# A change to a kernel

A Trainium2 kernel in raw Bass. Each change is traced through the code before it is run; then its result is given, and at the end why.

## The inputs

From the reference program:

~~~python
D_MODEL = 1024
BATCH = 1
SEQ = 512
DEPTH = 2
N_BRANCH = 4
BRANCH_WIDTH = D_MODEL // 2
POOL_WINDOWS = (2, 4, 8, 16)
POOL_GROUPS = len(POOL_WINDOWS)
POOL_GROUP_DIM = BRANCH_WIDTH // POOL_GROUPS
HGRN_HEAD_DIM = 128
HGRN_HEADS = BRANCH_WIDTH // HGRN_HEAD_DIM
HGRN_CHUNK = 64
GMLP_CHUNK = 128
GMLP_GROUPS = 4
GMLP_GROUP_DIM = BRANCH_WIDTH // GMLP_GROUPS
FOX_HEAD_DIM = 128
FOX_HEADS = BRANCH_WIDTH // FOX_HEAD_DIM
FOX_BLOCK = 128
N_IN = BRANCH_WIDTH * (1 + 4 + 2 + 3) + FOX_HEADS
PEER_HEADS = 8
PEER_N_KEYS = 128
PEER_N_EXPERTS = PEER_N_KEYS * PEER_N_KEYS
PEER_TOPK = 16
PEER_QUERY_DIM = 256
PEER_HALF = PEER_QUERY_DIM // 2
PEER_BLOCK = 128
ALPHA = (2.0 * DEPTH) ** 0.25
BETA = (8.0 * DEPTH) ** -0.25
LN_EPS = 1e-5
RMS_EPS = 1e-6
NEG_BIG = -1e30
kernel_name = "hybrid_pool_hgrn2_gmlp_fox_peer_deepnorm"
_drawn_inputs = setup_inputs
def setup_inputs(seed: int = 0) -> dict:
    key = jax.random.key(seed)
    ks = jax.random.split(key, 24)
    f32 = jnp.float32
    L, D, W = DEPTH, D_MODEL, BRANCH_WIDTH
    def nrm(k, shape, scale):
        return jax.random.normal(k, shape, f32) * scale
    return {
        "x": nrm(ks[0], (BATCH, SEQ, D), 1.0),
        "w_in": nrm(ks[1], (L, D, N_IN), D ** -0.5),
        "b_fox_f": nrm(ks[2], (L, FOX_HEADS), 0.1),
        "pool_w": nrm(ks[3], (L, POOL_GROUPS, POOL_GROUP_DIM, POOL_GROUP_DIM), POOL_GROUP_DIM ** -0.5),
        "pool_scale": 1.0 + nrm(ks[4], (L, W), 0.02),
        "hgrn_lb_logits": nrm(ks[5], (L, W), 0.1),
        "hgrn_norm_g": 1.0 + nrm(ks[6], (L, HGRN_HEAD_DIM), 0.02),
        "gmlp_ln_g": 1.0 + nrm(ks[7], (L, W), 0.02),
        "gmlp_ln_b": nrm(ks[8], (L, W), 0.02),
        "gmlp_ws": nrm(ks[9], (L, GMLP_GROUPS, GMLP_CHUNK, GMLP_CHUNK), 0.02),
        "gmlp_bs": 1.0 + nrm(ks[10], (L, GMLP_GROUPS, GMLP_CHUNK), 0.01),
        "w_gate": nrm(ks[11], (L, D, N_BRANCH * D), D ** -0.5),
        "b_gate": nrm(ks[12], (L, N_BRANCH * D), 0.02),
        "w_branch": nrm(ks[13], (L, N_BRANCH, W, D), BETA * W ** -0.5),
        "w_out": nrm(ks[14], (L, D, D), BETA * D ** -0.5),
        "ln1_g": 1.0 + nrm(ks[15], (L, D), 0.02),
        "ln1_b": nrm(ks[16], (L, D), 0.02),
        "peer_wq": nrm(ks[17], (L, D, PEER_HEADS * PEER_QUERY_DIM), D ** -0.5),
        "peer_keys": nrm(ks[18], (L, 2, PEER_HEADS, PEER_N_KEYS, PEER_HALF), PEER_HALF ** -0.5),
        "peer_u": nrm(ks[19], (L, PEER_N_EXPERTS, D), D ** -0.5),
        "peer_v": nrm(ks[20], (L, PEER_N_EXPERTS, D), BETA),
        "ln2_g": 1.0 + nrm(ks[21], (L, D), 0.02),
        "ln2_b": nrm(ks[22], (L, D), 0.02),
    }
def setup_inputs(seed=0):
    import zlib
    import numpy as np
    out = dict(_drawn_inputs(seed))
    spreads = {}
    factors = {'b_fox_f': 3.092,
     'pool_scale': 3.573,
     'hgrn_lb_logits': 8.0,
     'hgrn_norm_g': 4.133,
     'gmlp_ln_g': 29.332,
     'gmlp_ln_b': 29.96,
     'gmlp_bs': 14.59,
     'b_gate': 4.354}
    for name, (base, spread) in spreads.items():
        noise = np.random.default_rng([zlib.crc32(name.encode()), seed]).standard_normal(out[name].shape)
        drawn = base * np.exp(spread * noise) if base else spread * noise
        out[name] = __import__('jax').numpy.asarray(drawn.astype(out[name].dtype))
    for name, factor in factors.items():
        out[name] = (out[name] * factor).astype(out[name].dtype)
    return out
~~~

## The kernel

This version passes the check below. Parts that the changes do not touch are left out, as marked.

~~~python
import math
from contextlib import ExitStack
import concourse.bass as bass
from concourse import mybir
F32 = mybir.dt.float32
F32R = mybir.dt.float32r
U32 = mybir.dt.uint32
ALU = mybir.AluOpType
ACT = mybir.ActivationFunctionType
AX = mybir.AxisListType.X
ds = bass.ds
P = 128
D_MODEL = 1024
SEQ = 512
DEPTH = 2
KT = D_MODEL // P
NT = SEQ // P
# ... lines 18 to 26 left out
RMS_EPS = 1e-6
NEG_BIG = -1e30
LOWEST = -3.0e38
FOX_SCALE = float(P) ** -0.5
LEVELS = (64, 32, 16, 8)
# ... lines 32 to 37 stand in the diff
N_HI, N_HG, N_GV, N_FV = range(4)
W_IN_ORDER = (0, 1, 5, 7, 2, 8, 3, 4, 6, 9)
def make_link(eng, sem, start=0):
    done = [0]
    def link(ins):
        done[0] += 1
        ins.then_inc(sem, 1)
        eng.wait_ge(sem, start + done[0])
    link.done = done
    return link
def as_f32(v):
    return v.bitcast(F32)
def matmul_split(nc, out, lhsT, rhs, first, last):
    (lh, ll), (rh, rl) = lhsT, rhs
    nc.tensor.matmul(out, lh, rl, start=first, stop=False)
    nc.tensor.matmul(out, lh, rh, start=False, stop=False)
    return nc.tensor.matmul(out, ll, rh, start=False, stop=last)
def build_program(nc, a):
    with ExitStack() as whole:
        sems = {}
        def sem(name):
            if name not in sems:
                sems[name] = whole.enter_context(nc.semaphore(name))
            return sems[name]
        def sb(ctx, name, shape, dt=F32):
            return ctx.enter_context(nc.sbuf_tensor(name, shape, dt))
        bank = [whole.enter_context(nc.psum_tensor(f"bank{i}", [P, 512], F32)) for i in range(8)]
        xh = sb(whole, "xT_high", [P, KT, SEQ], F32R)
        xl = sb(whole, "xT_low", [P, KT, SEQ], F32R)
        ident = sb(whole, "ident", [P, P])
        iota_row = sb(whole, "iota_row", [P, P])
# ... lines 69 to 78 left out
        def clear(prefix=""):
            with nc.Block() as block:
                @block.gpsimd
                def _(pool):
                    for name, s in sems.items():
                        if name.startswith(prefix):
                            pool.sem_clear(s)
        def norm_stage(tag, x_tok, load_g, load_b, out_proj=None):
            x_dram = a["out"].rearrange("o (t p) d -> p (o t) d", p=P)
            with ExitStack() as ctx:
# ... lines 89 to 102 left out
                turned = sem(f"ln_turned")
# ... lines 104 to 107 left out
                w_high = sem(f"ln_w_high")
                w_low = sem(f"ln_w_low")
                if out_proj:
                    w_dram, merged = out_proj
                    w_raw = sb(ctx, "wo_raw", [P, 4, D_MODEL])
                    wh = sb(ctx, "wo_high", [P, KT, D_MODEL], F32R)
                    wl = sb(ctx, "wo_low", [P, KT, D_MODEL], F32R)
# ... lines 115 to 163 left out
                        def low(t):
                            for half in range(2):
                                dve.wait_ge(high_done, 2 * t + half + 1)
                                s = (slice(None), slice(4 * half, 4 * half + 4), slice(t * P, (t + 1) * P))
                                nc.vector.tensor_tensor(xl[s], bank[2 * (t % 2) + half][:].rearrange("p (q n) -> p q n", q=4),
                                                        as_f32(xh[s]), ALU.subtract).then_inc(low_done, 1)
# ... lines 170 to 202 left out
                        def high(t):
                            for half in range(2):
                                act.wait_ge(turned, 2 * t + half + 1)
                                nc.scalar.activation(xh[:, 4 * half:4 * half + 4, t * P:(t + 1) * P],
                                                     bank[2 * (t % 2) + half][:].rearrange("p (q n) -> p q n", q=4),
                                                     ACT.Copy).then_inc(high_done, 1)
# ... lines 209 to 310 left out
                        def high(i, b):
                            act.wait_ge(mm_done, 8 * i + 4 * b + 4)
                            for r in range(2):
                                act.wait_ge(loaded[r], 32 * i + 16 * b + 16)
                                nc.scalar.activation(wh[:, b, 4 * r:4 * r + 4, :], raw[:, r], ACT.Copy).then_inc(w_high, 1)
# ... lines 316 to 322 left out
                        def low(i, b):
                            for r in range(2):
                                dve.wait_ge(w_high, 4 * i + 2 * b + r + 1)
                                nc.vector.tensor_tensor(wl[:, b, 4 * r:4 * r + 4, :], raw[:, r], as_f32(wh[:, b, 4 * r:4 * r + 4, :]),
                                                        ALU.subtract).then_inc(w_low, 1)
# ... lines 328 to 333 left out
        with ExitStack() as ctx:
# ... lines 335 to 346 left out
            with nc.Block() as block:
                @block.sync
                def _(sp):
                    sp.dma_start(x_tok[:], a["x"].rearrange("o (t p) d -> p (o t) d", p=P)).then_inc(x_in, 16)
                    sp.dma_start(lbl[:], a["hgrn_lb_logits"]).then_inc(lb_in, 16)
                    sp.wait_ge(x_in, 16)
                    sp.dma_start(a["out"].rearrange("o (t p) d -> p (o t) d", p=P), x_tok[:]).then_inc(x_out0, 16)
                    sp.wait_ge(x_out0, 16)
# ... lines 355 to 390 left out
                def _(pe):
# ... lines 392 to 401 left out
                def _(dve):
# ... lines 403 to 434 left out
                def _(act):
                    act.wait_ge(lb_shift, 1)
                    nc.scalar.activation(lb_exp[:], lbl[:], ACT.Exp).then_inc(lb_expd, 1)
                    for n in range(2 * NT):
                        t, half = n // 2, n % 2
                        act.wait_ge(turned0, n + 1)
                        nc.scalar.activation(xh[:, 4 * half:4 * half + 4, t * P:(t + 1) * P],
                                             bank[n][:].rearrange("p (q n) -> p q n", q=4), ACT.Copy).then_inc(copied0, 1)
        with nc.Fori(0, DEPTH) as layer:
            with ExitStack() as upper:
                with ExitStack() as mix:
                    projT = sb(mix, "projT", [P, 6, 4, SEQ])
                    with ExitStack() as ctx:
                        projN = sb(ctx, "projN", [P, 4, NT, W])
                        ffT = sb(ctx, "ffT", [WT, SEQ])
                        with ExitStack() as c2:
                            w_ff = sb(c2, "w_ff", [P, KT, WT])
                            project_stage("in", lambda n: a["w_in"][layer, n], 3, projT, 2, projN, (w_ff, a["w_ff"][layer], ffT))
                        mixer_stage(nc, a, layer, sb, sem, bank, projT, projN, ffT, ident, lvl_mask, neg_mask, head_sel,
                                    pool_rc, scan_keep, one_minus_lb)
                    x_tok = upper.enter_context(nc.sbuf_tensor("x_tok", [P, NT, D_MODEL], F32, side="right"))
                    merging = ExitStack()
                    merged = merging.enter_context(nc.sbuf_tensor("merged", [P, KT, SEQ], F32, side="right"))
                    merge_stage(nc, a, layer, sb, sem, bank, projT, xh, xl, merged)
                norm_stage("ln1", x_tok, a["ln1_g"][layer].partition_broadcast(P), a["ln1_b"][layer].partition_broadcast(P),
                           out_proj=(a["w_out"][layer], merged))
                merging.close()
                with ExitStack() as ffn:
                    rowT = sb(ffn, "rowT", [P, SEQ])
                    colT = sb(ffn, "colT", [P, SEQ])
                    gateT = sb(ffn, "gateT", [P, SEQ])
                    with ExitStack() as ctx:
# ... lines 467 to 473 stand in the diff
                norm_stage("ln2", x_tok, a["ln2_g"][layer].partition_broadcast(P), a["ln2_b"][layer].partition_broadcast(P))
            clear()
def merge_stage(nc, a, layer, sb, sem, bank, projT, xh, xl, merged):
    KW = KT + WT
    with ExitStack() as ctx:
        brh = sb(ctx, "brh", [P, 2, WT, SEQ], F32R)
        brl = sb(ctx, "brl", [P, 2, WT, SEQ], F32R)
        raw = sb(ctx, "mg_raw", [P, 2, KW, P])
        wh = sb(ctx, "mg_wh", [P, 2, KW, P], F32R)
        wl = sb(ctx, "mg_wl", [P, 2, KW, P], F32R)
        b_gate = sb(ctx, "b_gate", [P, KT, 4])
        gate = sb(ctx, "gate", [P, 2, SEQ])
        prod = sb(ctx, "prod", [P, 2, SEQ])
# ... lines 487 to 489 left out
        w_high = sem("mg_w_high")
        w_low = sem("mg_w_low")
# ... lines 492 to 500 left out
        with nc.Block() as block:
            @block.sync
            def _(sp):
                sp.dma_start(b_gate[:], a["b_gate"][layer]).then_inc(bias_in, 16)
                for m in range(4):
                    def load(n, dt, b):
                        sp.wait_ge(w_low, n + 1)
                        sp.dma_start(raw[:, b], a["w_merge"][layer, m, dt]).then_inc(loaded[b], 16)
                    units(sp, m, load)
            @block.tensor
            def _(pe):
                pe.sem_inc(br_mm, 2)
                for m in range(4):
                    pe.wait_ge(br_low, m + 1)
                    def multiply(n, dt, b):
                        pe.wait_ge(gated, n + 1)
                        pe.wait_ge(w_low, n + 3)
                        for k in range(KT):
                            mm = matmul_split(nc, bank[b][:], (wh[:, b, k, :], wl[:, b, k, :]), (xh[:, k, :], xl[:, k, :]),
                                              k == 0, k == KT - 1)
                        mm.then_inc(gate_mm, 1)
                        pe.wait_ge(prods, n + 1)
                        for k in range(WT):
                            mm = matmul_split(nc, bank[2 + b][:], (wh[:, b, KT + k, :], wl[:, b, KT + k, :]),
                                              (brh[:, m % 2, k, :], brl[:, m % 2, k, :]), k == 0, k == WT - 1)
                        mm.then_inc(br_mm, 1)
                    units(pe, m, multiply)
            @block.scalar
            def _(act):
                act.sem_inc(gated, 2)
                def split_branch(m):
                    if m >= 2:
                        act.wait_ge(br_mm, KT * (m - 1) + 2)
                    nc.scalar.activation(brh[:, m % 2], projT[:, m], ACT.Copy).then_inc(br_high, 1)
                def high(n, b):
                    act.wait_ge(br_mm, n + 1)
                    act.wait_ge(loaded[b], 16 * (n // 2) + 16 if isinstance(n, int) else 8 * (n - b) + 16)
                    nc.scalar.activation(wh[:, b], raw[:, b], ACT.Copy).then_inc(w_high, 1)
# ... lines 539 to 542 left out
                for m in range(4):
                    if m < 3:
                        split_branch(m + 1)
                    def sigmoids(n, dt, b, last=False):
                        act.wait_ge(gate_mm, n + 1)
                        act.wait_ge(prods, n + 1)
                        nc.scalar.activation(gate[:, b, :], bank[b][:], ACT.Sigmoid, bias=b_gate[:, ds(dt, 1), m]).then_inc(gated, 1)
# ... lines 550 to 560 left out
            def _(dve):
                V = nc.vector
                dve.sem_inc(w_low, 2)
                dve.sem_inc(prods, 2)
                dve.sem_inc(added, 2)
                def split_branch(m):
                    dve.wait_ge(br_high, m + 1)
                    V.tensor_tensor(brl[:, m % 2], projT[:, m], as_f32(brh[:, m % 2]), ALU.subtract).then_inc(br_low, 1)
                def low(n, b):
                    dve.wait_ge(w_high, n + 1)
                    V.tensor_tensor(wl[:, b], raw[:, b], as_f32(wh[:, b]), ALU.subtract).then_inc(w_low, 1)
# ... lines 572 to 574 left out
                for m in range(4):
                    if m < 3:
                        split_branch(m + 1)
                    def products(n, dt, b, last=False):
# ... lines 579 to 581 left out
                        if m == 0:
                            V.tensor_tensor(merged[:, ds(dt, 1), :], gate[:, b:b + 1, :], bank[2 + b][:].unsqueeze(1), ALU.mult).then_inc(prods, 1)
                            V.engine_nop().then_inc(added, 1)
                        else:
                            V.tensor_tensor(prod[:, b, :], gate[:, b, :], bank[2 + b][:], ALU.mult).then_inc(prods, 1)
                            dve.wait_ge(prods, n + 3)
                            V.tensor_tensor(merged[:, ds(dt, 1), :], merged[:, ds(dt, 1), :], prod[:, b:b + 1, :], ALU.add).then_inc(added, 1)
                        if not last:
                            low(n + 2, b)
                    if m < 3:
                        units(dve, m, products)
                    else:
                        with dve.Fori(0, KT // 2 - 1) as i:
                            for b in range(2):
# ... lines 596 to 602 stand in the diff
        sc = sb(ctx, "sc", [P, N_LISTS, P])
        sc2 = sb(ctx, "sc2", [P, N_LISTS, P])
        best = sb(ctx, "best", [P, N_LISTS, K])
        best_ix = sb(ctx, "best_ix", [P, N_LISTS, K], U32)
        best_ixf = sb(ctx, "best_ixf", [P, N_LISTS, K])
        cand = sb(ctx, "cand", [P, H, K * K])
        cand2 = sb(ctx, "cand2", [P, H, K * K])
        top = sb(ctx, "top", [P, H, K])
        pos = sb(ctx, "pos", [P, H, K], U32)
# ... lines 612 to 618 stand in the diff
        total = sb(ctx, "total", [P, H])
        keys_in = sem("rt_keys_in")
        scored = sem("rt_scored")
        sc_ready = sem("rt_sc_ready")
        sc_free = sem("rt_sc_free")
        shifted = sem("rt_shifted")
        expd = sem("rt_expd")
        routed = sem("rt_routed")
# ... lines 627 to 688 stand in the diff
                    link(ins)
                    for n in range(N_LISTS):
                        V.max_index(best_ix[:, n, 0:8], best[:, n, 0:8], sc[:, n, :])
                        ins = V.match_replace(sc2[:, n, :], best[:, n, 0:8], sc[:, n, :], LOWEST)
                    link(ins)
                    V.engine_nop().then_inc(sc_free, 1)
# ... lines 695 to 702 left out
                    link(V.tensor_tensor(cand[:].rearrange("p h (i j) -> p h i j", i=K),
                                         pairs[:, :, 0, :].unsqueeze(3).to_broadcast([P, H, K, K]),
                                         pairs[:, :, 1, :].unsqueeze(2).to_broadcast([P, H, K, K]), ALU.add))
                    for h in range(H):
                        ins = V.max(top[:, h, 0:8], cand[:, h, :])
                    link(ins)
                    for h in range(H):
                        V.max_index(pos[:, h, 0:8], top[:, h, 0:8], cand[:, h, :])
                        ins = V.match_replace(cand2[:, h, :], top[:, h, 0:8], cand[:, h, :], LOWEST)
                    link(ins)
                    for h in range(H):
                        ins = V.max(top[:, h, 8:16], cand2[:, h, :])
                    link(ins)
# ... lines 716 to 721 stand in the diff
                    link(V.tensor_scalar(rank[:, 1, :], pf, K - 1, None, ALU.bitwise_and))
                    link(V.tensor_copy(rankf[:], rank[:]))
                    lists = best_ixf[:].rearrange("p (h two) k -> p h two k", two=2)
# ... lines 725 to 734 stand in the diff
                    link(V.tensor_tensor(gate[:], gate[:], total[:].unsqueeze(2).to_broadcast([P, H, K]), ALU.mult))
                    V.engine_nop().then_inc(routed, 1)
def spread_stage(nc, a, sb, sem, bank, iota_row, rowT, colT, gateT):
    STEP = 16
    with ExitStack() as ctx:
        hot_row = sb(ctx, "hot_row", [P, STEP, P])
        hot_col = sb(ctx, "hot_col", [P, STEP, P])
        cols = sb(ctx, "cols", [P, 3, STEP])
        rows = sb(ctx, "rows", [P, STEP // 2])
        stage = sb(ctx, "stage", [P, 2, P, TB])
# ... lines 745 to 750 left out
        with nc.Block() as block:
# ... lines 752 to 757 left out
            def _(pool):
                def body(n, b, q, m):
                    pool.wait_ge(spread, 4 * n + 4)
                    nc.gpsimd.tensor_copy(rows[:], rowT[:, ds(n * STEP + STEP // 2, STEP // 2)])
                    pool.drain()
                    for s in range(STEP // 2):
                        ins = nc.gpsimd.tensor_scalar(hot_row[:, STEP // 2 + s, :], iota_row[:], rows[:, s:s + 1], None, ALU.is_equal)
                        if s % 4 == 3:
                            ins.then_inc(rows_hot, 1)
                steps(pool, body)
            @block.vector
            def _(dve):
                def body(n, b, q, m):
# ... lines 771 to 773 left out
                    nc.vector.tensor_copy(cols[:, 1, :], gateT[:, ds(n * STEP, STEP)]).then_inc(chain, 1)
# ... lines 775 to 784 left out
                dve.sem_inc(cols_hot, 4)
                steps(dve, body)
            @block.tensor
            def _(pe):
                pe.sem_inc(spread, 4)
                def body(n, b, q, m):
                    for g in range(4):
# ... lines 792 to 795 left out
                        for s in range(4):
                            mm = nc.tensor.matmul(bank[g][:, s * P:(s + 1) * P], hot_row[:, 4 * g + s, :], hot_col[:, 4 * g + s, :],
                                                  start=True, stop=True)
                        mm.then_inc(spread, 1)
                steps(pe, body)
            @block.scalar
            def _(act):
                act.sem_inc(kept, 4)
                act.sem_inc(stored[0], 16)
                act.sem_inc(stored[1], 16)
                def body(n, b, q, m):
                    act.wait_ge(stored[b], 16 * m + 16)
                    for g in range(4):
                        act.wait_ge(spread, 4 * n + g + 5)
                        nc.scalar.activation(stage[:, b, :, ds(q * STEP + 4 * g, 4)],
                                             bank[g][:].rearrange("p (t c) -> p c t", t=4), ACT.Copy).then_inc(kept, 1)
                steps(act, body)
            @block.sync
            def _(sp):
                per = 4 * TB // STEP
                with sp.Fori(0, NTB // 2) as m:
                    for b in range(2):
                        sp.wait_ge(kept, (2 * m + b) * per + per + 4)
                        sp.dma_start(a["gates"][:, 2 * m + b], stage[:, b]).then_inc(stored[b], 16)
                for b in range(2):
                    sp.wait_ge(stored[b], 16 * (NTB // 2) + 16)
def experts_stage(nc, a, layer, sb, sem, bank, xh, xl, x_tok):
    V, A = nc.vector, nc.scalar.activation
    H = EC // 2
    with ExitStack() as ctx:
        ur = sb(ctx, "u_raw", [P, EC, KT, P])
        uh = sb(ctx, "u_high", [P, EC, KT, P], F32R)
        ul = sb(ctx, "u_low", [P, EC, KT, P], F32R)
        vr = sb(ctx, "v_raw", [P, EC, D_MODEL])
        vh = sb(ctx, "v_high", [P, EC, D_MODEL], F32R)
        vl = sb(ctx, "v_low", [P, EC, D_MODEL], F32R)
        G = sb(ctx, "G", [P, NTB, EC, TB])
        hid = sb(ctx, "hid", [P, EC, SEQ])
# ... lines 834 to 840 stand in the diff
        v_low = sem("ex_v_low")
        h_mm = sem("ex_h_mm")
        h_act = sem("ex_h_act")
        w_mul = sem("ex_w_mul")
        w_high = sem("ex_w_high")
        w_low = sem("ex_w_low")
# ... lines 847 to 869 stand in the diff
                pe.sem_inc(y_mm, 16)
                def hidden(n):
                    for c in range(EC):
                        pe.wait_ge(h_act, EC * n + c + 1)
                        pe.wait_ge(u_low, EC * n + c + 5)
                        for k in range(KT):
                            mm = matmul_split(nc, bank[c][:], (uh[:, c, k, :], ul[:, c, k, :]), (xh[:, k, :], xl[:, k, :]),
# ... lines 877 to 900 stand in the diff
                def split_u(n, c):
# ... lines 902 to 925 stand in the diff
                dve.sem_inc(v_low, 4)
                dve.sem_inc(w_mul, 4)
                dve.sem_inc(w_low, 4)
                dve.sem_inc(y_add, 8)
                V.tensor_scalar(x_tok[:], x_tok[:], ALPHA, None, ALU.mult).then_inc(scaled, 1)
                dve.wait_ge(scaled, 1)
# ... lines 932 to 973 stand in the diff
    NL = len(LEVELS)
    with ExitStack() as ctx:
        tmp = [sb(ctx, f"tmp{i}", [P, WT, SEQ]) for i in range(2)]
        att = sb(ctx, "att", [P, NT, WT, P])
# ... lines 978 to 1020 left out
        after = ([(("level", i), 2) for i in range(NL + 1)] + [(("keys", 0), 1)] + [(("tile", t), 1) for t in range(NT)]
                 + [(("norm", 0), 2)])
        first_step, at = {}, 0
        for part, count in after:
# ... lines 1025 to 1030 left out
        with nc.Block() as block:
            @block.sync
            def _(sp):
                for name, dst, src in (
# ... lines 1035 to 1039 left out
                    sp.dma_start(dst[:], src).then_inc(params_in[name], 16)
                sp.dma_start(bs_row[:].rearrange("p g t -> p (g t)"),
                             a["gmlp_bs"][layer].partition_broadcast(P)).then_inc(params_in["bs"], 16)
            @block.gpsimd
            def _(pool):
                nc.gpsimd.memset(fones[:], 1.0).then_inc(fones_done, 1)
                pool.wait_ge(params_in["ws"], 16)
                nc.gpsimd.affine_select(out=ws[:], in_=ws[:], compare_op=ALU.is_ge, fill=0.0, base=0,
                                        pattern=[[0, WT], [1, P]], channel_multiplier=-1).then_inc(ws_masked, 1)
# ... lines 1049 to 1060 left out
                def turn(n):
                    pe.wait_ge(fx_p, n + 1)
                    if n:
                        pe.wait_ge(fx_pt, n)
                    for j in range(n % NT + 1):
                        mm = nc.tensor.transpose(bank[6][:, j * P:(j + 1) * P], prob[:, n % 2, j * P:(j + 1) * P], ident[:])
                    mm.then_inc(fx_turned, 1)
# ... lines 1068 to 1222 left out
            def _(dve):
# ... lines 1224 to 1342 left out
                V.tensor_tensor(tmp[0][:], tmp[0][:], k, ALU.mult).then_inc(kd_x, 1)
                dve.wait_ge(kd_e, 2)
                V.tensor_tensor(q, q, cumb, ALU.mult).then_inc(qin_x, 1)
# ... lines 1346 to 1365 left out
                V.tensor_scalar(ss[:], ss[:], 1.0 / P, RMS_EPS, ALU.mult, ALU.add).then_inc(ss_ready, 1)
# ... lines 1367 to 1372 left out
                V.tensor_tensor(tmp[0][:], tmp[0][:], hg, ALU.mult).then_inc(o_normed, 1)
# ... lines 1374 to 1377 left out
def kernel(**inputs):
# ... lines 1379 to 1385 left out
    arrays = {
# ... lines 1387 to 1405 left out
        "peer_u": _layout(i["peer_u"], (L, P, NG, EC, KT, P), (0, 2, 5, 3, 4, 1)),
        "peer_v": _layout(i["peer_v"], (L, P, P, D_MODEL), (0, 1, 2, 3)),
    }
    for n in ("ln1_g", "ln1_b", "ln2_g", "ln2_b"):
        arrays[n] = np.ascontiguousarray(i[n])
# ... lines 1411 to 1416 stand in the diff
    return r.results[0]["out_dram"]
~~~

## The check

Each version is built for the chip and then run in the instruction-level simulator with its race detector on. The run must end, and the outputs must be finite and agree with the reference within bounds. A version can fail by a data race, a semaphore race, a deadlock, NaN or inf, wrong values, a read of memory that it has not written, or a refusal by the build. The simulator fills memory that was never written with NaN and refuses most reads of bytes that still belong to an earlier tile. The race detector takes semaphore waits and drains, with what follows from them, as order. Queue order serves between TensorE's matmuls and transposes, except in the row-tile case below; on another engine it does not order a compute instruction's write after an earlier compute instruction's read, whatever the distance. It also counts as data races, when nothing orders them, two engines on one PSUM bank and 32-partition quadrant, reads included; two matmuls from different row tiles of one tiling mode into one bank and quadrant; and two Pool instructions in which different Q7 cores both read or both write the same 16 partitions, the cores being counted from each operand's start partition. A wait on an engine's compute instruction covers its earlier compute instructions. Most reads of SBUF or PSUM bytes last written under another tensor's name are refused, padding included.

## Change 1, to the kernel above

~~~diff
--- before.py
+++ after.py
@@ -32,6 +32,9 @@
 DIAG = 8
 EC = 4
 NG = P // EC
+AHEAD_ROUTE = 2 * NT
+NG_AHEAD = AHEAD_ROUTE
+NG_FULL = NG - NG_AHEAD
 TB = 64
 NTB = SEQ // TB
 T_POOL, T_HQ, T_GU, T_FQ, T_HF, T_FK = range(6)
@@ -467,7 +470,8 @@
                         qT = sb(ctx, "qT", [P, 4, 4, SEQ])
                         clear("pj_")
                         project_stage("pq", lambda n: a["peer_wq"][layer, n], 2, qT)
-                        route_stage(nc, a, layer, sb, sem, bank, qT, ident, iota_row, rowT, colT, gateT)
+                        route_stage(nc, a, layer, sb, sem, bank, qT, (xh, xl), ident, iota_row, rowT, colT, gateT)
+                        clear("ex_")
                     spread_stage(nc, a, sb, sem, bank, iota_row, rowT, colT, gateT)
                 experts_stage(nc, a, layer, sb, sem, bank, xh, xl, x_tok)
                 clear("ln_")
@@ -596,7 +600,60 @@
                                 products(KT * m + 2 * i + b, 2 * i + b, b)
                         for b in range(2):
                             products(KT * m + KT - 2 + b, KT - 2 + b, b, last=True)
-def route_stage(nc, a, layer, sb, sem, bank, qT, ident, iota_row, rowT, colT, gateT):
+class HiddenAhead:
+    def __init__(self, nc, a, layer, ctx, sb, sem, bank, x, first):
+        self.nc, self.a, self.layer, self.bank, self.x, self.first = nc, a, layer, bank, x, first
+        self.ur = sb(ctx, f"ahead{first}_u_raw", [P, EC, KT, P])
+        self.uh = sb(ctx, f"ahead{first}_u_high", [P, EC, KT, P], F32R)
+        self.ul = sb(ctx, f"ahead{first}_u_low", [P, EC, KT, P], F32R)
+        self.hid = sb(ctx, f"ahead{first}_hid", [P, EC, SEQ])
+        self.u_in = [sem(f"ex_u_in{r}") for r in range(2)]
+        self.h_out = [sem(f"ex_h_out{r}") for r in range(2)]
+        self.u_high = sem("ex_u_high")
+        self.u_low = sem("ex_u_low")
+        self.h_mm = sem("ex_h_mm")
+        self.h_act = sem("ex_h_act")
+    def load(self, sp, n, r):
+        H = EC // 2
+        sp.wait_ge(self.u_low, EC * n + H * r + H)
+        sp.dma_start(self.ur[:, H * r:H * r + H],
+                     self.a["peer_u"][self.layer, NG_FULL + self.first + n, :, H * r:H * r + H]).then_inc(self.u_in[r], 16)
+    def store(self, sp, n, r):
+        H = EC // 2
+        sp.wait_ge(self.h_act, EC * n + H * r + H + 4)
+        sp.dma_start(self.a["hidden"][self.first + n, :, H * r:H * r + H], self.hid[:, H * r:H * r + H]).then_inc(self.h_out[r], 16)
+    def loads_and_stores(self, sp, groups):
+        for r in range(2):
+            self.load(sp, 0, r)
+        with sp.Fori(0, groups - 1) as n:
+            for r in range(2):
+                self.load(sp, n + 1, r)
+            for r in range(2):
+                self.store(sp, n, r)
+        for r in range(2):
+            self.store(sp, groups - 1, r)
+        for r in range(2):
+            sp.wait_ge(self.h_out[r], 16 * groups + 16)
+    def high(self, act, n, c):
+        act.wait_ge(self.u_in[c // (EC // 2)], 16 * n + 16)
+        act.wait_ge(self.h_mm, EC * n + c + 1)
+        self.nc.scalar.activation(self.uh[:, c], self.ur[:, c], ACT.Copy).then_inc(self.u_high, 1)
+    def low(self, pool, n, c):
+        pool.wait_ge(self.u_high, EC * n + c + 1)
+        self.nc.gpsimd.tensor_tensor(self.ul[:, c], self.ur[:, c], as_f32(self.uh[:, c]), ALU.subtract).then_inc(self.u_low, 1)
+    def multiply(self, pe, n, c):
+        xh, xl = self.x
+        pe.wait_ge(self.h_act, EC * n + c + 1)
+        pe.wait_ge(self.u_low, EC * n + c + 5)
+        for k in range(KT):
+            mm = matmul_split(self.nc, self.bank[4 + c][:], (self.uh[:, c, k, :], self.ul[:, c, k, :]), (xh[:, k, :], xl[:, k, :]),
+                              k == 0, k == KT - 1)
+        mm.then_inc(self.h_mm, 1)
+    def gelu(self, act, n, c):
+        act.wait_ge(self.h_mm, EC * n + c + 5)
+        act.wait_ge(self.h_out[c // (EC // 2)], 16 * n + 16)
+        self.nc.scalar.activation(self.hid[:, c, :], self.bank[4 + c][:], ACT.Gelu_apprx_tanh).then_inc(self.h_act, 1)
+def route_stage(nc, a, layer, sb, sem, bank, qT, x, ident, iota_row, rowT, colT, gateT):
     H, K = PEER_HEADS, TOPK
     with ExitStack() as ctx:
         keys = sb(ctx, "keys", [P, N_LISTS, P])
@@ -612,7 +669,6 @@
         rank = sb(ctx, "rank", [P, 2, H * K], U32)
         rankf = sb(ctx, "rankf", [P, 2, H * K])
         hit = sb(ctx, "hit", [P, H * K, K])
-        hit2 = sb(ctx, "hit2", [P, H * K, K])
         row = sb(ctx, "row", [P, PAIRS])
         col = sb(ctx, "col", [P, PAIRS])
         gate = sb(ctx, "pgate", [P, H, K])
@@ -627,62 +683,100 @@
         turned = sem("rt_turned")
         taken = sem("rt_taken")
         chain = sem("rt_chain")
+        ahead = HiddenAhead(nc, a, layer, ctx, sb, sem, bank, x, 0)
+        LEAD = 2
+        def chunks(step, eng, t, start, stop):
+            for j in range(start, stop):
+                step(eng, 2 * t + (LEAD + j) // EC, (LEAD + j) % EC)
         with nc.Block() as block:
             @block.sync
             def _(sp):
                 sp.dma_start(keys[:], a["peer_keys"][layer]).then_inc(keys_in, 16)
+                for r in range(2):
+                    sp.sem_inc(ahead.h_out[r], 16)
+                ahead.loads_and_stores(sp, AHEAD_ROUTE)
+            @block.gpsimd
+            def _(pool):
+                pool.sem_inc(ahead.u_low, 4)
+                with pool.Fori(0, AHEAD_ROUTE) as n:
+                    for c in range(EC):
+                        ahead.low(pool, n, c)
             @block.tensor
             def _(pe):
                 def score(t):
                     for j in range(4):
-                        if t:
-                            pe.wait_ge(sc_ready, 4 * (t - 1) + j + 1)
+                        pe.wait_ge(sc_ready, 4 * t + j + 1)
+                        if j == 3 and t:
+                            pe.wait_ge(taken, 3 * t)
                         for q in range(4):
                             n = 4 * j + q
                             mm = nc.tensor.matmul(bank[j][:, q * P:(q + 1) * P], qT[:, n // 4, n % 4, t * P:(t + 1) * P],
                                                   keys[:, n, :], start=True, stop=True)
                         mm.then_inc(scored, 1)
-                def turn(t):
+                def turn(t, scores_kept):
                     pe.wait_ge(routed, t + 1)
+                    pe.wait_ge(sc_ready, scores_kept)
                     for j, src in enumerate((row, col, gate)):
-                        if t:
-                            pe.wait_ge(taken, 3 * (t - 1) + j + 1)
                         v = src[:] if j < 2 else src[:].rearrange("p h k -> p (h k)")
-                        nc.tensor.transpose(bank[4 + j][:, 0:P], v, ident[:]).then_inc(turned, 1)
+                        nc.tensor.transpose(bank[3][:, j * P:(j + 1) * P], v, ident[:]).then_inc(turned, 1)
                 pe.sem_inc(turned, 3)
+                pe.sem_inc(ahead.h_mm, 4)
                 pe.wait_ge(keys_in, 16)
                 score(0)
-                for t in range(NT):
-                    if t + 1 < NT:
-                        score(t + 1)
-                    turn(t)
+                for c in range(LEAD):
+                    ahead.multiply(pe, 0, c)
+                for t in range(NT - 1):
+                    chunks(ahead.multiply, pe, t, 0, 2)
+                    score(t + 1)
+                    chunks(ahead.multiply, pe, t, 2, 8)
+                    turn(t, 4 * t + 12)
+                chunks(ahead.multiply, pe, NT - 1, 0, 8 - LEAD)
+                turn(NT - 1, 4 * NT + 4)
             @block.scalar
             def _(act):
                 def keep_scores(t):
-                    if t:
-                        act.wait_ge(sc_free, t)
+                    act.wait_ge(sc_free, t + 1)
                     for j in range(4):
                         act.wait_ge(scored, 4 * t + j + 1)
                         nc.scalar.activation(sc[:, 4 * j:4 * j + 4, :].rearrange("p q n -> p (q n)"), bank[j][:],
                                              ACT.Copy).then_inc(sc_ready, 1)
-                keep_scores(0)
-                for t in range(NT):
-                    if t + 1 < NT:
-                        keep_scores(t + 1)
+                def gelu_and_next(act, n, c):
+                    ahead.gelu(act, n, c)
+                    ahead.high(act, n + 1, c)
+                def exponentials(t):
                     act.wait_ge(shifted, t + 1)
                     nc.scalar.activation(gate[:], gate[:], ACT.Exp).then_inc(expd, 1)
+                def keep_pairs(t):
                     for j, dst in enumerate((rowT, colT, gateT)):
                         act.wait_ge(turned, 3 * t + j + 4)
-                        nc.scalar.activation(dst[:, t * P:(t + 1) * P], bank[4 + j][:, 0:P], ACT.Copy).then_inc(taken, 1)
+                        nc.scalar.activation(dst[:, ds(t * P, P)], bank[3][:, j * P:(j + 1) * P], ACT.Copy).then_inc(taken, 1)
+                act.sem_inc(sc_ready, 4)
+                act.sem_inc(taken, 3)
+                act.sem_inc(sc_free, 1)
+                act.sem_inc(ahead.h_act, 4)
+                keep_scores(0)
+                for c in range(EC):
+                    ahead.high(act, 0, c)
+                for c in range(LEAD):
+                    gelu_and_next(act, 0, c)
+                with act.Fori(0, NT - 1) as t:
+                    chunks(gelu_and_next, act, t, 0, 2)
+                    keep_scores(t + 1)
+                    chunks(gelu_and_next, act, t, 2, 6)
+                    exponentials(t)
+                    chunks(gelu_and_next, act, t, 6, 8)
+                    keep_pairs(t)
+                chunks(gelu_and_next, act, NT - 1, 0, 8 - LEAD - EC)
+                chunks(ahead.gelu, act, NT - 1, 8 - LEAD - EC, 8 - LEAD)
+                exponentials(NT - 1)
+                keep_pairs(NT - 1)
             @block.vector
             def _(dve):
                 V = nc.vector
                 with dve.Fori(0, NT) as t:
                     dve.sem_clear(chain)
                     link = make_link(dve, chain)
-                    dve.wait_ge(turned, 3 * t + 3)
-                    link(V.memset(total[:], 0.0))
-                    dve.wait_ge(sc_ready, 4 * t + 4)
+                    dve.wait_ge(sc_ready, 4 * t + 8)
                     link(V.memset(total[:], 0.0))
                     for n in range(N_LISTS):
                         ins = V.max(best[:, n, 0:8], sc[:, n, :])
@@ -716,6 +810,7 @@
                     for h in range(H):
                         ins = V.max_index(pos[:, h, 8:16], top[:, h, 8:16], cand2[:, h, :])
                     link(ins)
+                    dve.wait_ge(turned, 3 * t + 3)
                     V.tensor_tensor(gate[:], top[:], top[:, :, 0:1].to_broadcast([P, H, K]), ALU.subtract).then_inc(shifted, 1)
                     pf = pos[:].rearrange("p h k -> p (h k)")
                     V.tensor_scalar(rank[:, 0, :], pf, 4, None, ALU.logical_shift_right)
@@ -725,10 +820,10 @@
                     for side, dst in enumerate((row, col)):
                         link(V.tensor_tensor(hit[:], rankf[:, side, :].unsqueeze(2).to_broadcast([P, H * K, K]),
                                              iota_row[:, 0:K].unsqueeze(1).to_broadcast([P, H * K, K]), ALU.is_equal))
-                        link(V.tensor_tensor(hit2[:].rearrange("p (h k) j -> p h k j", h=H),
+                        link(V.tensor_tensor(hit[:].rearrange("p (h k) j -> p h k j", h=H),
                                              hit[:].rearrange("p (h k) j -> p h k j", h=H),
                                              lists[:, :, side, :].unsqueeze(2).to_broadcast([P, H, K, K]), ALU.mult))
-                        link(V.tensor_reduce(dst[:], hit2[:], AX, ALU.add))
+                        link(V.tensor_reduce(dst[:], hit[:], AX, ALU.add))
                     dve.wait_ge(expd, t + 1)
                     link(V.tensor_reduce(total[:], gate[:], AX, ALU.add))
                     link(V.reciprocal(total[:], total[:]))
@@ -834,7 +929,9 @@
         wh = sb(ctx, "w_high", [P, 2, EC, SEQ], F32R)
         wl = sb(ctx, "w_low", [P, 2, EC, SEQ], F32R)
         u_in = [sem(f"ex_u_in{r}") for r in range(2)]
-        v_in, G_in = sem("ex_v_in"), sem("ex_G_in")
+        v_in = [sem(f"ex_v_in{r}") for r in range(2)]
+        G_in = sem("ex_G_in")
+        hid_in = sem("ex_hid_in")
         u_high = sem("ex_u_high")
         u_low = sem("ex_u_low")
         v_high = sem("ex_v_high")
@@ -847,23 +944,25 @@
         y_mm = sem("ex_y_mm")
         y_add = sem("ex_y_add")
         scaled = sem("ex_scaled")
-        def in_pairs(eng, body, last):
-            with eng.Fori(0, NG // 2 - 1) as i:
-                for b in range(2):
-                    body(2 * i + b, b)
-            for b in range(2):
-                last(NG - 2 + b, b)
         with nc.Block() as block:
             @block.sync
             def _(sp):
-                with sp.Fori(0, NG) as n:
+                def gates_and_v(n):
+                    sp.wait_ge(w_mul, EC * n + EC)
+                    sp.dma_start(G[:], a["gates"][:, :, ds(n * EC, EC), :]).then_inc(G_in, 16)
+                    for r in range(2):
+                        cols = slice(r * 512, (r + 1) * 512)
+                        sp.wait_ge(v_low, EC * n + 2 * r + 2)
+                        sp.dma_start(vr[:, :, cols], a["peer_v"][layer, :, ds(n * EC, EC), cols]).then_inc(v_in[r], 16)
+                with sp.Fori(0, NG_FULL) as n:
                     for r in range(2):
                         sp.wait_ge(u_low, EC * n + H * r + H)
                         sp.dma_start(ur[:, H * r:H * r + H], a["peer_u"][layer, n, :, H * r:H * r + H]).then_inc(u_in[r], 16)
-                    sp.wait_ge(w_mul, EC * n + EC)
-                    sp.dma_start(G[:], a["gates"][:, :, ds(n * EC, EC), :]).then_inc(G_in, 16)
-                    sp.wait_ge(v_low, EC * n + EC)
-                    sp.dma_start(vr[:], a["peer_v"][layer, :, ds(n * EC, EC), :]).then_inc(v_in, 16)
+                    gates_and_v(n)
+                with sp.Fori(0, NG_AHEAD) as m:
+                    sp.wait_ge(w_low, EC * NG_FULL + EC * m + EC)
+                    sp.dma_start(hid[:], a["hidden"][m]).then_inc(hid_in, 16)
+                    gates_and_v(m + NG_FULL)
             @block.tensor
             def _(pe):
                 pe.sem_inc(h_mm, 4)
@@ -877,24 +976,28 @@
                                               k == 0, k == KT - 1)
                         mm.then_inc(h_mm, 1)
                 def output(n, b):
-                    pe.wait_ge(v_low, EC * n + EC + 4)
                     pe.wait_ge(w_low, EC * n + EC + 4)
                     for j in range(2 * NT):
-                        tok, cols = slice(j // 2 * P, (j // 2 + 1) * P), slice(j % 2 * 512, (j % 2 + 1) * 512)
+                        tok, cols = slice(j % NT * P, (j % NT + 1) * P), slice(j // NT * 512, (j // NT + 1) * 512)
+                        if j % NT == 0:
+                            pe.wait_ge(v_low, EC * n + 2 * (j // NT) + 6)
                         pe.wait_ge(y_add, 8 * n + j + 5)
                         for c in range(EC):
                             mm = matmul_split(nc, bank[4 + j % 4][:], (wh[:, b, c, tok], wl[:, b, c, tok]),
                                               (vh[:, c, cols], vl[:, c, cols]), c == 0, c == EC - 1)
                         mm.then_inc(y_mm, 1)
                 hidden(0)
-                with pe.Fori(0, NG // 2 - 1) as i:
+                with pe.Fori(0, NG_FULL // 2 - 1) as i:
                     hidden(2 * i + 1)
                     output(2 * i, 0)
                     hidden(2 * i + 2)
                     output(2 * i + 1, 1)
-                hidden(NG - 1)
-                output(NG - 2, 0)
-                output(NG - 1, 1)
+                hidden(NG_FULL - 1)
+                output(NG_FULL - 2, 0)
+                output(NG_FULL - 1, 1)
+                with pe.Fori(NG_FULL // 2, NG // 2) as i:
+                    output(2 * i, 0)
+                    output(2 * i + 1, 1)
             @block.scalar
             def _(act):
                 act.sem_inc(h_act, 4)
@@ -902,24 +1005,34 @@
                     act.wait_ge(u_in[c // H], 16 * n + 16)
                     act.wait_ge(h_mm, EC * n + c + 1)
                     A(uh[:, c], ur[:, c], ACT.Copy).then_inc(u_high, 1)
-                def group(n, b, last=False):
+                def group(n, b, ahead=False, last=False):
                     for c in range(EC):
-                        act.wait_ge(h_mm, EC * n + c + 5)
-                        act.wait_ge(w_low, EC * n + c + 1)
-                        A(hid[:, c, :], bank[c][:], ACT.Gelu_apprx_tanh).then_inc(h_act, 1)
-                        if not last:
-                            split_u(n + 1, c)
+                        if not ahead:
+                            act.wait_ge(h_mm, EC * n + c + 5)
+                            act.wait_ge(w_low, EC * n + c + 1)
+                            A(hid[:, c, :], bank[c][:], ACT.Gelu_apprx_tanh).then_inc(h_act, 1)
+                            if not last:
+                                split_u(n + 1, c)
                         if c == 0:
                             act.wait_ge(y_mm, 8 * n + 8)
                         act.wait_ge(w_mul, EC * n + c + 5)
                         A(wh[:, b, c, :], hid[:, c, :], ACT.Copy).then_inc(w_high, 1)
-                    act.wait_ge(v_in, 16 * n + 16)
-                    act.wait_ge(y_mm, 8 * n + 16)
-                    for c in range(EC):
-                        A(vh[:, c, :], vr[:, c, :], ACT.Copy).then_inc(v_high, 1)
+                    for r in range(2):
+                        act.wait_ge(v_in[r], 16 * n + 16)
+                        act.wait_ge(y_mm, 8 * n + NT * r + 12)
+                        for c in range(0, EC, 2):
+                            A(vh[:, c:c + 2, r * 512:(r + 1) * 512], vr[:, c:c + 2, r * 512:(r + 1) * 512],
+                              ACT.Copy).then_inc(v_high, 1)
                 for c in range(EC):
                     split_u(0, c)
-                in_pairs(act, group, lambda n, b: group(n, b, last=(b == 1)))
+                with act.Fori(0, NG_FULL // 2 - 1) as i:
+                    group(2 * i, 0)
+                    group(2 * i + 1, 1)
+                group(NG_FULL - 2, 0)
+                group(NG_FULL - 1, 1, last=True)
+                with act.Fori(NG_FULL // 2, NG // 2) as i:
+                    group(2 * i, 0, ahead=True)
+                    group(2 * i + 1, 1, ahead=True)
             @block.vector
             def _(dve):
                 dve.sem_inc(u_low, 4)
@@ -932,42 +1045,64 @@
                 def split_u(n, c):
                     dve.wait_ge(u_high, EC * n + c + 1)
                     V.tensor_tensor(ul[:, c], ur[:, c], as_f32(uh[:, c]), ALU.subtract).then_inc(u_low, 1)
+                def times_gates(n, c):
+                    h = hid[:, c, :].rearrange("p (q t) -> p q t", t=TB)
+                    V.tensor_tensor(h, h, G[:, :, c, :], ALU.mult).then_inc(w_mul, 1)
+                def weights_low(n, b, c):
+                    dve.wait_ge(w_high, EC * n + c + 1)
+                    V.tensor_tensor(wl[:, b, c, :], hid[:, c, :], as_f32(wh[:, b, c, :]), ALU.subtract).then_inc(w_low, 1)
                 def weigh(n, b, last=False):
                     dve.wait_ge(G_in, 16 * n + 16)
                     for c in range(EC):
-                        h = hid[:, c, :]
                         dve.wait_ge(h_act, EC * n + c + 5)
-                        V.tensor_tensor(h.rearrange("p (q t) -> p q t", t=TB), h.rearrange("p (q t) -> p q t", t=TB),
-                                        G[:, :, c, :], ALU.mult).then_inc(w_mul, 1)
+                        times_gates(n, c)
                         if not last:
                             split_u(n + 1, c)
-                        dve.wait_ge(w_high, EC * n + c + 1)
-                        V.tensor_tensor(wl[:, b, c, :], h, as_f32(wh[:, b, c, :]), ALU.subtract).then_inc(w_low, 1)
-                def add(n):
-                    for j in range(2 * NT):
-                        part = x_tok[:, j // 2, j % 2 * 512:(j % 2 + 1) * 512]
-                        dve.wait_ge(y_mm, 8 * n + j + 17)
-                        dve.wait_ge(y_add, 8 * n + j + 1)
-                        V.tensor_tensor(part, part, bank[4 + j % 4][:], ALU.add).then_inc(y_add, 1)
-                def split_v(n):
-                    for c in range(EC):
-                        dve.wait_ge(v_high, EC * n + c + 1)
-                        V.tensor_tensor(vl[:, c, :], vr[:, c, :], as_f32(vh[:, c, :]), ALU.subtract).then_inc(v_low, 1)
+                        weights_low(n, b, c)
+                def add(n, j):
+                    part = x_tok[:, j % NT, j // NT * 512:(j // NT + 1) * 512]
+                    dve.wait_ge(y_mm, 8 * n + j + 17)
+                    dve.wait_ge(y_add, 8 * n + j + 1)
+                    V.tensor_tensor(part, part, bank[4 + j % 4][:], ALU.add).then_inc(y_add, 1)
+                def split_v(n, r):
+                    cols = slice(r * 512, (r + 1) * 512)
+                    for c in range(0, EC, 2):
+                        dve.wait_ge(v_high, EC * n + 2 * r + c // 2 + 1)
+                        V.tensor_tensor(vl[:, c:c + 2, cols], vr[:, c:c + 2, cols], as_f32(vh[:, c:c + 2, cols]),
+                                        ALU.subtract).then_inc(v_low, 1)
+                def finish(n, more=True):
+                    for r in range(2):
+                        for j in range(NT * r, NT * r + NT):
+                            add(n, j)
+                        if more:
+                            split_v(n + 1, r)
+                def weigh_and_finish(n, b):
+                    dve.wait_ge(G_in, 16 * n + 32)
+                    dve.wait_ge(hid_in, 16 * (n - NG_FULL) + 32)
+                    for j in range(NT):
+                        times_gates(n + 1, j)
+                        add(n, j)
+                    split_v(n + 1, 0)
+                    for j in range(NT, 2 * NT):
+                        weights_low(n + 1, b, j - NT)
+                        add(n, j)
+                    split_v(n + 1, 1)
                 for c in range(EC):
                     split_u(0, c)
                 weigh(0, 0)
-                split_v(0)
-                with dve.Fori(0, NG // 2 - 1) as i:
+                for r in range(2):
+                    split_v(0, r)
+                with dve.Fori(0, NG_FULL // 2 - 1) as i:
                     weigh(2 * i + 1, 1)
-                    add(2 * i)
-                    split_v(2 * i + 1)
+                    finish(2 * i)
                     weigh(2 * i + 2, 0)
-                    add(2 * i + 1)
-                    split_v(2 * i + 2)
-                weigh(NG - 1, 1, last=True)
-                add(NG - 2)
-                split_v(NG - 1)
-                add(NG - 1)
+                    finish(2 * i + 1)
+                weigh(NG_FULL - 1, 1, last=True)
+                finish(NG_FULL - 2)
+                with dve.Fori(NG_FULL // 2 - 1, NG // 2 - 1) as i:
+                    weigh_and_finish(2 * i + 1, 0)
+                    weigh_and_finish(2 * i + 2, 1)
+                finish(NG - 1, more=False)
 def mixer_stage(nc, a, layer, sb, sem, bank, projT, projN, ffT, ident, lvl_mask, neg_mask, head_sel,
                 pool_rc, scan_keep, one_minus_lb):
     V = nc.vector
@@ -1411,6 +1546,7 @@
     nc = bacc.Bacc("TRN2", target_bir_lowering=False, num_devices=1)
     a = {n: nc.dram_tensor(f"{n}_dram", x.shape, mybir.dt.from_np(x.dtype), kind="ExternalInput").ap() for n, x in arrays.items()}
     a["gates"] = nc.dram_tensor("gates_scratch", (P, NTB, P, TB), F32, kind="Internal").ap()
+    a["hidden"] = nc.dram_tensor("hidden_scratch", (NG_AHEAD, P, EC, SEQ), F32, kind="Internal").ap()
     a["out"] = nc.dram_tensor("out_dram", (1, SEQ, D_MODEL), F32, kind="ExternalOutput").ap()
     build_program(nc, a)
     r = run_bass_kernel_spmd(nc, [{f"{n}_dram": x for n, x in arrays.items()}], core_ids=[0])
~~~

### Trace

1. Hunks in order.
- Constants: `AHEAD_ROUTE` = 8, `NG_AHEAD` = 8, `NG_FULL` = 24 (NG = 32, EC = 4, NT = 4).
- Call site: passes `(xh, xl)` and adds `clear("ex_")` after `route_stage`.
- `HiddenAhead`: tiles `ur`, `uh`, `ul`, `hid`; banks 4..7; semaphores `ex_u_in`, `ex_h_out`, `ex_u_high`, `ex_u_low`, `ex_h_mm`, `ex_h_act`; a new Pool subtract into F32R.
- `hit2` removed; the product is written in place into `hit`.
- `route_stage`: transposes move from `bank[4+j]` to columns `j*P` of `bank[3]`; ScalarE becomes a `Fori`; presets added to `sc_ready` (4), `taken` (3), `sc_free` (1).
- DVE: the `turned` wait moves down to the `gate` write.
- `experts_stage`: `v_in` split in halves, `hid_in` new, output order `j % NT`, groups 24..31 take `hid` from DRAM.
- `hidden_scratch` (8, P, 4, 512).

2. Space in `route_stage`, per partition. Added: 3×16384 + 8192 = 57344; removed 8192. Stage tiles: keys, sc, sc2 24576; best trio 3072; cand pair 16384; top, pos 1024; rank pair 2048; hit 8192; row, col, gate, total about 1568; ahead 57344: 114208. Outside: xh, xl 32768; qT 32768; x_tok 16384; rowT trio 6144: 88064. Sum 202272 against about 212992 usable. The constants of lines 69 to 78 are left out, so the total cannot be completed; about 10 KiB remains for them.

3. Pool's new instruction: `gpsimd.tensor_tensor(self.ul[:, c], self.ur[:, c], as_f32(self.uh[:, c]), ...)`. All operands are in SBUF and start at partition 0, so each Q7 core keeps its own 16 partitions. Whether GpSimd may write float32r, the Trainium skill does not say.

4. Ahead pipeline counts, chunk index g = 4n + c.
- `low` writes `ul[c]` after `u_high >= g+1`; `high` waited `h_mm >= g+1`, which with preset 4 is multiply(n-1, c). The earlier PE read of `ul` and `uh` is covered.
- `load(n, r)` waits `u_low >= 4n+2r+2`: n=0 gives 2 and 4, met by the preset; n=1, r=0 gives 6, the lows of chunks 0 and 1. `ur` is free.
- `multiply` waits `h_act >= g+1` (gelu of g-4 has read the bank) and `u_low >= g+5` (its own low).
- `gelu` waits `h_out >= 16n+16`: n=0 preset 16; n=1 is 32, store(0, r) complete. `store` waits `h_act >= 4n+2r+6`, both gelus. The final wait 16·8+16 = 144 matches preset plus 8 stores.
- Chunks: PE runs g = 0,1, then 8t+2..8t+9, last 26..31: 32. ScalarE's last `gelu_and_next` is g = 27, issuing high(7,3). No group 8 is touched.

5. Could the route queues wait in a cycle? At t=0 PE issues mult 0..3, score(1), mult 4..9, turn(0). ScalarE issues gelu 0..3 with high(1,·), keep_scores(1), gelu 4..7, exp(0), gelu 8,9, keep_pairs(0). high(1,0) needs load(1,0), which needs lows 0,1: available. gelu 4 needs store(0,0); SP issues it after load(1,1), needing lows 2,3. keep_scores(1) needs `sc_free >= 2`, DVE's first release. mult 8 needs high(2,0), issued after gelu 4. turn(0) needs `routed >= 1`, hence exp(0), which precedes gelu 8 and needs only `shifted >= 1` with `turned >= 3` preset. No cycle forms, and t=3 has the same shape.

6. Bank 3 is now shared by score j=3, three transposes and ScalarE's copies.
- turn(t) waits `sc_ready >= 4t+12`: t=0 gives 12 = 4 + keep_scores(0) + keep_scores(1), so bank 3's scores are copied out. Last turn: 20 = 4 + 16. Closed by that wait.
- score(t), j=3 waits `taken >= 3*t`. With `act.sem_inc(taken, 3)`: score(1) waits 3, the preset; score(2) waits 6 = preset + keep_pairs(0). In PE order score(2) follows turn(0), so keep_pairs(0) is the right one; score(3) waits 9, keep_pairs(1). The count agrees.
- turn(3) follows turn(2) with no score between. It waits `sc_ready >= 20` and `routed >= 4`; neither follows keep_pairs(2) directly. mult 30, 31 wait on lows after high(7,2), high(7,3), which ScalarE issues after keep_pairs(2); a wait on ScalarE's later instruction covers the earlier ones. Ordered.

7. Do the copies in `keep_pairs` overlap the transposes inside one turn? PE: `nc.tensor.transpose(bank[3][:, j * P:(j + 1) * P], v, ident[:]).then_inc(turned, 1)` for j = 0, 1, 2, with no wait between them. ScalarE: `act.wait_ge(turned, 3 * t + j + 4)` and then reads `bank[3][:, j * P:(j + 1) * P]`. At t=0, j=0 the wait is 4 = preset 3 + the first transpose only. The copy of columns 0..127 then reads bank 3, all four quadrants, while transposes j=1 (columns 128..255) and j=2 (256..383) write the same bank. Nothing orders transpose 1 before the copy, which waited for 4 and not 6, and nothing orders it after. The earlier waits of ScalarE reach PE only up to mult 9 (`h_mm >= 14`), issued before turn(0). In the passing code each j had its own bank, 4+j. The Trainium skill's page "PSUM — Partial Sum Buffer" states that two engines on one bank and quadrant collide even at disjoint columns, and the check counts that pair as a data race. The same holds for j=1 against transpose 2, and for every t.

8. DVE in route. `gate`, `row` and `col` are all written after the moved `dve.wait_ge(turned, 3 * t + 3)`, which is turn(t-1) complete. ScalarE's exp(t) follows through `shifted`. `sc_ready >= 4t+8` is keep_scores(t) done. The in-place `hit` has a `link` after each instruction, so the next `is_equal` write follows the reduce.

9. `clear("ex_")` sits in its own block after the route block, whose SP ended on the `h_out` waits, so `hidden_scratch` is written and the shared counters restart at 0. `ex_h_out` is cleared too.

10. `experts_stage`, briefly.
- `hid` load m=0 waits `w_low >= 96+4 = 100`, all of group 23's weights_low; m=7 waits 128, group 30's. `weigh_and_finish(23, 0)` waits `hid_in >= 16·(-1)+32 = 16` and `G_in >= 400`, the 25th load.
- `v_low >= 4n+2r+6` in `output`: n=0 gives 6 and 8, two increments per half above preset 4.
- `y_mm >= 8n+4r+12`: n=1, r=0 gives 20 = 16 + j 0..3 of output(0), the readers of the first column half.
- Group 24: ScalarE's `wh` copies precede the `vh` copies; DVE issues times_gates 0..3 before split_v(24, 0). output(23) j=4 needs `y_add >= 193`, add(23, 0), already issued. No cycle.
- Buffer parity: group 24 uses b=0 on all three engines.

11. Weighing. The pipeline counts, the experts stage and the clears close on printed lines. Two build questions stay open, the SBUF total and the float32r output on Pool, and either would come first if it refused. The fault the printed lines establish is step 7: ScalarE's read of bank 3 after one transpose, unordered against the next two, present on every schedule from turn(0) of layer 0. The forecast is a data race on PSUM bank 3.

Verdict before the run: it fails with a data race (chance of passing: 5 in 100).

### Result

The version failed with a data race.

~~~text
PsumBankConflict: PSUM bank conflict (core 0): Activation READ(bank3) and the earlier PE WRITE(bank3) both use PSUM bank 3, partitions 0-31, and nothing orders them: the earlier instruction is PE instruction #3367 and engine Activation is only synchronized with PE instructions through #3365.
Prior Instruction I-4334 :  PE Matmult out=[dt.float32@bank3_set+256:[[512, 128], [1, 128]]] in=[dt.float32@ident_set:[[128, 128], [1, 128]], dt.float32@pgate_set:[[128, 128], [1, 128]]] start_tensor_calc=True stop_tensor_calc=True is_transpose=True tile_size=(128, 128) tile_position=(0, 0)  update:S[rt_turned]++1
Current Instruction I-5156 : ACT Activation out=[dt.float32@rowT_set:R[Activation_tmp_5154][[512, 128], [1, 128]]] in=[dt.float32@bank3_set:[[512, 128], [1, 128]], 0, 1, 0] func=ActivationFunctionType.Copy  update:S[rt_taken]++1
~~~

## Trying a fix

Step 7 found it. PE instruction #3367, the transpose writing `bank3_set+256` from `pgate_set`, is j=2; #3365 is j=0, all that `3 * t + j + 4` counts when ScalarE's copy into `rowT` reads columns 0..127. That copy must follow all three transposes: `3 * t + 6`.

~~~diff
--- before.py
+++ after.py
@@ -749,5 +749,5 @@
                 def keep_pairs(t):
                     for j, dst in enumerate((rowT, colT, gateT)):
-                        act.wait_ge(turned, 3 * t + j + 4)
+                        act.wait_ge(turned, 3 * t + 6)
                         nc.scalar.activation(dst[:, ds(t * P, P)], bank[3][:, j * P:(j + 1) * P], ACT.Copy).then_inc(taken, 1)
                 act.sem_inc(sc_ready, 4)
~~~

With the preset of 3, count `3 * t + 6` is reached only when all of turn(t) is done, so no copy meets a transpose in bank 3. PE issues the three without waiting on a copy, so no cycle forms; turn(3) still follows keep_pairs(2) through chunk 30. The build accepted the space and the Pool output. The main risk is a later fault in `experts_stage` or a value error that the race hid. Chance of passing: 80 in 100.

The patched version passed the check.

The run bears out the cause and both build claims of the forecast. No number in the try needs correcting. The patch cures the fault: one count changes, and the packing into bank 3 stays. It gives up letting the first copies begin while later transposes of the same turn run, which one bank does not allow. No other printed place needs the same mend. The patched version was not run on a chip.

## Why change 1 failed

The deciding rule is printed with the check: two engines on one PSUM bank and quadrant need an order between them. The Trainium skill's page "PSUM — Partial Sum Buffer" agrees, disjoint columns included. Before the change the per-piece wait was enough, because each piece had its own bank, `bank[4 + j]`. A chip would be harmed when the accesses overlap: that page reports a `PSUM_COLLISION` error, status 1004, and mostly wrong data for the reader.

The trace in hindsight. The forecast before the first run was right, and step 7 decided it.

Step 6's order of turn(3) after keep_pairs(2) through chunk 30 holds. A second path exists, through DVE: `routed >= 4` needs exp(3), which ScalarE issues after keep_pairs(2). `sc_ready >= 20` gives no such path, since keep_scores(3) is issued before keep_pairs(2).

The runs settle both open doubts: the build accepted the SBUF total and Pool's float32r output. Step 2's sum rested on left-out lines, as it said. It also left out the printed `ident` and `iota_row`, 512 bytes each, so about 9.5 KiB remained for the constants, not about 10.

To carry over. When outputs that had separate PSUM banks are packed into column ranges of one bank, recheck each reader against every TensorE write to that bank in the quadrants it reads, not only the write of its own columns. Either the reader's wait covers the write, or the write waits for the read.
